# A change to a kernel

A Trainium2 kernel in Tile for eight cores. Each change is traced through the code before it is run; then its result is given, and at the end why.

## The inputs

From the reference program:

~~~python
D_MODEL = 1024
BATCH = 1
SEQ = 256
DEPTH = 2
GRID_W = 64
CTX_LEN = 256
HEAD_DIM = 64
ATTN_WIDTH = D_MODEL // 2
N_HEADS = ATTN_WIDTH // HEAD_DIM
N_KV_HEADS = N_HEADS // 4
GQA_GROUP = N_HEADS // N_KV_HEADS
KV_WIDTH = N_KV_HEADS * HEAD_DIM
ROPE_PAIRS = HEAD_DIM // 4
ROPE_THETA = 10000.0
Q_BLOCK = 128
ATTN_SCALE = HEAD_DIM ** -0.5
LRU_WIDTH = D_MODEL // 4
LRU_BLOCKS = 4
LRU_BLOCK = LRU_WIDTH // LRU_BLOCKS
LRU_CONV_W = 4
LRU_PAD = (2, 1)
LRU_C = 8.0
SC_WIDTH = D_MODEL // 4
SC_CONV_W = 3
SC_PAD = (1, 1)
MIX_WIDTH = ATTN_WIDTH + LRU_WIDTH + SC_WIDTH
IN_WIDTH = ATTN_WIDTH + 2 * KV_WIDTH + 2 * LRU_WIDTH + 3 * SC_WIDTH
D_FF = (8 * D_MODEL // 3 + 127) // 128 * 128
N_MOD = 9
EPS = 1e-6
kernel_name = 'hymba_style_diffusion_hybrid_block'
~~~

The reference program's inputs, by name, type and shape, before any split over the cores:

~~~text
x: bfloat16 [1, 256, 1024]
c: bfloat16 [1, 1024]
ctx: bfloat16 [1, 256, 1024]
c_ctx: bfloat16 [1024]
w_mod: bfloat16 [2, 1024, 9216]
b_mod: bfloat16 [2, 9216]
norm_g: bfloat16 [2, 3, 1024]
w_ffn_in: bfloat16 [2, 2, 1024, 5632]
w_ffn_out: bfloat16 [2, 2, 2816, 1024]
w_in: bfloat16 [2, 1024, 2048]
q_norm_g: bfloat16 [2, 64]
k_norm_g: bfloat16 [2, 64]
lru_conv_w: bfloat16 [2, 4, 256]
lru_conv_b: bfloat16 [2, 256]
lru_wa: bfloat16 [2, 2, 4, 64, 64]
lru_ba: bfloat16 [2, 2, 256]
lru_wx: bfloat16 [2, 2, 4, 64, 64]
lru_bx: bfloat16 [2, 2, 256]
lru_lambda: bfloat16 [2, 2, 256]
sc_conv_w: bfloat16 [2, 3, 256]
sc_conv_b: bfloat16 [2, 256]
grp_norm_g: bfloat16 [2, 1024]
w_out: bfloat16 [2, 1024, 1024]
final_norm_g: bfloat16 [1024]
~~~

## The kernel

This version passes the check below. Parts that the changes do not touch are left out, as marked.

~~~python
import math
import ml_dtypes
import numpy as np
from concourse import mybir
import concourse.bass as bass
from concourse.kernels.custom_comms.mesh import tile_mesh_einops_device
AF = mybir.ActivationFunctionType
OP = mybir.AluOpType
AX = mybir.AxisListType
BF = mybir.dt.bfloat16
F32 = mybir.dt.float32
F16 = mybir.dt.float16
G8 = [list(range(8))]
ALL = ("core_a", "core_b", "hbm")
CL = 44.0
N = 256
HN = 128
DFF = 352
CH = ((0, 128), (128, 128), (256, 96))
TW = 131
MAGIC = 1597463007.0
def input_shard_spec():
    return {
        "w_ffn_out": (None, None, ALL, None),
        "w_out": (None, None, ALL),
    }
# ... lines 27 to 53 left out
def kernel(tc, ins, outs):
# ... lines 55 to 65 left out
    SILU, EXP = "silu_and_others", "natural_log_exp_and_others"
    def load_table(name):
        if table[0] != name:
            nc.scalar.preload_act_table_set(name)
            table[0] = name
    def act(out, in_, func, **kw):
        need = {AF.Exp: "natural_log_exp_and_others", AF.Ln: "natural_log_exp_and_others", AF.Silu: "silu_and_others"}.get(func)
        if need:
            load_table(need)
        i = nc.scalar.activation(out, in_, func, **kw)
        last[0] = i
        return i
    V = nc.vector
    last = [None]
    def mm(*a, **k):
        last[0] = nc.tensor.matmul(*a, **k)
        return last[0]
    ET = mybir.EngineType
    I32 = mybir.dt.int32
    with tc.sbuf_pool(name="w", bufs=1) as wp, tc.sbuf_pool(name="c", bufs=1) as cp, \
# ... lines 86 to 94 left out
        PA = cp.tile([40, 128], BF, name="PA")
        wmA = wp.tile([128, 8, 256], BF, name="wm256")
# ... lines 97 to 100 left out
        bc = cp.tile([128, 392], BF, name="bc")
# ... lines 102 to 104 left out
        xin = [sp.tile([128, 2, 1024], BF, name=f"rx{h}") for h in range(2)]
        xsrc = [ins[nm][0].rearrange("(a p) n -> p a n", p=128) for nm in ("ctx", "x")]
        e(out=xin[0][:], in_=xsrc[0])
        win, wout, wmx, wmo, wmd = {}, {}, {}, {}, {}
# ... lines 109 to 115 left out
        def later(cost, out, in_):
            queue.append((cost, out, in_, key[0]))
# ... lines 118 to 121 left out
        def used(*k):
            uses[k] = uses.get(k, 0) + 1
        def closed(k):
            g = gates.get(k)
            return g is not None and uses.get(g, 0) < (1 if g[0] == "mod" else 2)
        def ensure(k):
            while any(q[3] == k for q in queue):
                issue(next(i for i, q in enumerate(queue) if q[3] == k))
            return arr[k]
        def issue(j):
            cost, o, i_, k = queue.pop(j)
            credit[0] -= cost
            dma[0] = max(dma[0], now[0]) + cost
            arr.setdefault(k, Ev())
            if not any(q[3] == k for q in queue):
                arr[k].t = dma[0] + 2.0
            i = e(out=o, in_=i_)
            if last[0] is not None and now[0] > 0:
                tc.add_manual_dep(i.ins, last[0].ins.name,
                                  mybir.DependencyInfo(mybir.DependencyClass.Sync, mybir.DependencyReason.DATA),
                                  reason="pace")
        def pump(us):
            credit[0] += us
            while credit[0] > 0:
                j = next((j for j, q in enumerate(queue) if not closed(q[3])), None)
                if j is None:
                    credit[0] = 0.0
                    break
                issue(j)
        def load_win(l, f):
            key[0] = ("win", l, f)
            a = wp.tile([128, 8, 704], BF, name="win", bufs=2)
            v = ins["w_ffn_in"][l, f].rearrange("(k p) n -> p k n", p=128)
            for q in range(4):
                ks = slice(q * 2, q * 2 + 2)
                for g in range(2):
                    later(0.55, a[:, ks, g * DFF:(g + 1) * DFF], v[:, ks, bass.ds(pid * DFF + 2816 * g, DFF)])
            win[l, f] = a
        def load_wout(l, f):
            key[0] = ("wou", l, f)
            b = wp.tile([128, 3, 1024], BF, name="wou", bufs=2)
            o = ins["w_ffn_out"][l, f]
            later(0.75, b[:, 0, :], o[0:128])
            later(0.75, b[:, 1, :], o[128:256])
            later(0.6, b[0:96, 2, :], o[256:352])
            wout[l, f] = b
        def load_mod(l, m0, m1, bufs):
            key[0] = ("mod", l, m0)
            n = (m1 - m0) * 128
            t = wp.tile([128, 8, n], BF, name=f"wm{n}", bufs=bufs)
            step = 4 if n < 700 else 2
            for q in range(0, 8, step):
                later(0.36 * n * step / 512, t[:, q:q + step, :], wmv[l][:, q:q + step, bass.ds(1024 * m0 + pid * n, n)])
            wmd[l, m0] = t
        def load_mix(l):
            key[0] = ("mix", l)
            a = wp.tile([128, 8, 384], BF, name=f"wmx{l}")
            b = wp.tile([128, 8, 128], BF, name=f"wmo{l}")
# ... lines 180 to 190 left out
        PR = cp.tile([26, 2, 128], BF, name="PR")
        V.memset(PR[:], 0.0)
        PM = cp.tile([26, 128], BF, name="PM")
        V.memset(PM[:], 0.0)
        do = bass.ds(pid * 128, 128)
        fc = cp.tile([128, 640], F32, name="fc")
        gwt = cp.tile([128, 2, 2, 64], BF, name="gw")
        gw = [gwt[:, :, l] for l in range(2)]
        ocol = bass.ds(odd * 32, 32)
        def p(k, out, in_):
            key[0] = k
            later(0.4, out, in_)
        def params():
# ... lines 204 to 207 left out
            g(out=PM[2:10, 32:64], in_=cw[:, other])
            g(out=PM[10:12, 0:96].rearrange("p (a c) -> p a c", a=3), in_=cwb[:, own].unsqueeze(1).broadcast_to([2, 3, 32]))
            g(out=PM[10:12, 96:128], in_=cwb[:, other])
            g(out=PM[12:14, 64:128].rearrange("p (d c) -> p d c", d=2), in_=ins["lru_ba"][:, :, own])
# ... lines 212 to 224 left out
        load_win(0, 0)
        key[0] = "x1"
        later(1.6, xin[1][:], xsrc[1])
        load_mod(0, 2, 5, 1)
        p("pr", PR[13:22], ins["b_mod"].rearrange("l (m e) -> m l e", m=9)[:, :, do])
        p("pr", PR[22:25], ins["norm_g"].rearrange("l n e -> n l e")[:, :, do])
        p("pr", PR[25:26, 0], ins["final_norm_g"].unsqueeze(0)[:, do])
        load_wout(0, 0)
        key[0] = "par"
# ... lines 234 to 252 left out
        gsel = bc[:, 256:260]
        oneb = bc[:, 260:261]
        idh = cp.tile([128, 128], F16, name="idh")
        sfill = cp.tile([128, N], F16, name="sfill")
        id0 = cp.tile([128, 128], F32, name="id0")
        eps = cp.tile([128, 1], F32, name="eps")
        one = cp.tile([128, 1], F32, name="one")
        cl = cp.tile([128, 1], F32, name="cl")
        PC = cp.tile([128, 2, 26], F32, name="PC")
        PX = cp.tile([128, 2, 13], F32, name="PX")
        PCA = cp.tile([128, 40], F32, name="PCA")
        rbt = [[cp.tile([128, 258], F32, name=f"rb{h}{i}") for i in range(2)] for h in range(2)]
        rbi = [0, 0]
        def small(shape, dt=F32):
            return pS_.tile(shape, dt, name="s")
        PE, ACT, DVE, POOL = "PE", "ACT", "DVE", "POOL"
        class Task:
            def __init__(self, gen, t, pri):
                self.gen, self.ready, self.pri, self.done = gen, t, pri, Ev()
                self.req = None
# ... lines 273 to 275 left out
        slots = {"a": [0.0] * 3, "o": [0.0] * 3, "s": [0.0] * 2}
        def put(tag):
            slots[tag].append(cur[0].ready)
        def spawn(gen):
            t = Task(gen, cur[0].ready if cur[0] else now[0], cur[0].pri if cur[0] else 0)
            tasks.append(t)
            return t.done
        def advance(t):
            cur[0] = t
            try:
                t.req = next(t.gen)
            except StopIteration:
                t.done.t = t.ready
                tasks.remove(t)
        DYN = True
        LA, LB = 0.2, 0.9
# ... lines 292 to 351 left out
        def rsqrt(src, n, scale, tag, half=True):
            v = sp.tile([128, n], F32, name=f"nv{tag}")
            y = sp.tile([128, n], F32, name=f"ny{tag}")
            a = sp.tile([128, n], F32, name=f"na{tag}")
            y16 = sp.tile([128, n], F16, name=f"nz{tag}")
            yield DVE, 0.07
            V.tensor_scalar(v[:], src, 0.5 * scale, 0.5e-6, OP.mult, OP.add)
            yield DVE, 0.07
            V.tensor_scalar(y[:].bitcast(I32), v[:].bitcast(I32), -0.5, MAGIC - 4194304.0, OP.mult, OP.add)
            for it in range(2):
                if n == 2:
# ... lines 363 to 370 left out
                yield DVE, 0.07
                o = y if it == 0 or not half else y16
                V.scalar_tensor_tensor(o[:], a[:], 1.5, y[:], OP.subtract, OP.mult)
            return y16 if half else y
        def bcast_rows(h, y, out):
            yield "s"
            yield PE, 0.13, 0.25
            ps = small([128, N])
            for t in range(2):
                mm(ps[:, t * 128:(t + 1) * 128], y[:, t:t + 1].to_broadcast([128, 128]), idh[:], start=True, stop=True)
            rb = rbt[h][rbi[h] % 2]
            rbi[h] += 1
            yield ACT, 0.26
            act(rb[:, 0:N], ps[:], AF.Copy)
            put("s")
            out.append(rb)
        xr = [None, None]
        gpr, gate, shs = {}, {}, {}
        def mod_mm(w, nt):
            ps = pS_.tile([128, 72, 2], F32, name="s")
            for j in range(nt):
                for k in range(8):
                    mm(ps[:, j, :], w[:, k, j * 128:(j + 1) * 128], c2[:, k, :], start=(k == 0), stop=(k == 7))
            return ps
        def mod_ag(ps, nt, tag):
            sb = sp.tile([128, nt * 2], F32, name=f"ms{tag}")
            V.tensor_copy(sb[:], ps[:, 0:nt, :].rearrange("p t v -> p (t v)"))
            G = sp.tile([128, 8, nt * 2], F32, name=f"mg{tag}")
            tile_mesh_einops_device(tc, G[:], sb[:], repeat="R p f -> S p R f", replica_groups=G8, stream=2)
            return G
        for l in range(2):
            gpr[l] = cp.tile([128, 3, 2], F32, name=f"gpr{l}")
            gate[l] = cp.tile([128, 3, 2], F32, name=f"gate{l}")
            shs[l] = cp.tile([128, 3, 2, 2], F16, name=f"shs{l}")
        def mod_fin(l, G, m0, m1):
            k = m1 - m0
            md = sp.tile([128, k, 2], F32, name=f"md{m0}")
            gv = G[:].rearrange("p r f -> p (r f)").rearrange("p (m r v) -> p m r v", r=8, v=2)
            yield DVE, 0.07
            V.tensor_copy(md[:].unsqueeze(2), gv[:, :, bass.ds(pid, 1), :])
            yield DVE, 0.07
            V.tensor_tensor(md[:], md[:], PC[:, l, 13 + m0:13 + m1].unsqueeze(2).broadcast_to([128, k, 2]), OP.add)
            for m in range(m0, m1):
                n = m // 3
                yield DVE, 0.07, 0.2
                if m % 3 == 0:
                    V.tensor_copy(shs[l][:, n, :, 0], md[:, m - m0])
                elif m % 3 == 1:
                    V.tensor_scalar(gpr[l][:, n], md[:, m - m0], 1.0, PC[:, l, 22 + n:23 + n], OP.add, OP.mult)
                else:
                    V.tensor_scalar(gate[l][:, n], md[:, m - m0], 1.0 if n == 1 else 0.5, None, OP.mult)
        Tb = [None, None]
        def norm_send(h, gcol, sh):
            S = sp.tile([128, TW], F32, name=f"S{h}", bufs=2)
            sq = sp.tile([128, N], BF, name=f"sq{h}")
            yield ACT, 0.31, 0.0
            act(sq[:], xr[h][:], AF.Square)
            yield DVE, 0.33, 0.5
            V.tensor_scalar(S[:, 0:HN].bitcast(F16), xr[h][:], gcol, None, OP.mult)
            if sh is None:
                V.memset(S[:, HN:HN + 1], 0.0)
            else:
                V.tensor_copy(S[:, HN:HN + 1].bitcast(F16), sh)
            yield "s"
            yield PE, 0.1, 0.3
            ps = small([128, 2])
            for t in range(2):
                mm(ps[:, t:t + 1], sq[:, t * 128:(t + 1) * 128], oneb, start=True, stop=True)
            yield DVE, 0.07
            V.tensor_copy(S[:, HN + 1:TW], ps[:])
            put("s")
            T = sp.tile([128, 8, TW], F32, name=f"T{h}", bufs=2)
            if sh is None:
                stop[0] = False
                spawn(filler(9))
            yield POOL, 0.1, 2.5
            tile_mesh_einops_device(tc, T[:], S[:], repeat="R p f -> S p R f", replica_groups=G8, stream=h)
            Tb[h] = T
        def ssum(h, T):
            ss = sp.tile([128, 2], F32, name=f"ssum{h}")
            yield DVE, 0.09
            V.tensor_reduce(ss[:], T[:, :, HN + 1:TW].rearrange("p r t -> p t r"), AX.X, OP.add)
            return ss
        def rb_newton(h, T, out):
            ss = yield from ssum(h, T)
            y = yield from rsqrt(ss[:], 2, 1.0 / 1024, h)
            yield from bcast_rows(h, y, out)
        def rs_table(ss, n, scale, tag):
            lg = sp.tile([128, n], F32, name=f"lg{tag}")
            y = sp.tile([128, n], F16, name=f"yt{tag}")
            yield ACT, 0.1, 0.25
            act(lg[:], ss, AF.Ln, scale=scale, bias=eps[:])
            yield ACT, 0.1, 0.25
            act(y[:], lg[:], AF.Exp, scale=-0.5)
            return y
        def rb_table(h, T, out, after):
            ss = yield from ssum(h, T)
            yield after
            y = yield from rs_table(ss[:], 2, 1.0 / 1024, h)
            yield from bcast_rows(h, y, out)
        rx = [None, None]
        def rhs(T, k):
            if T.dtype == F16:
                return T[:, k, 0:N + 2]
            return T[:, k, 0:HN + 1].bitcast(F16)
        sev = {}
        def to_table(name, after):
            yield after
            yield ACT, 1.3
            load_table(name)
        NOW = Ev()
        NOW.t = 0.0
        def stage(n):
            cur[0].pri = n
        def ffn(l, f, h, rbgen=None, after=None, tail=False):
            sev.setdefault((l, f, h), Ev())
            yield ensure(("win", l, f))
            W = win[l, f]
            T = Tb[h]
            if tail:
                stop[0] = True
            hid = sp.tile([128, 3, N], F16, name=f"hid{h}")
            rbl = []
            rbe = spawn(rbgen(rbl) if rbgen else rb_newton(h, T, rbl))
            z, sg, evs = {}, {}, []
            tags = {}
            pools = {"a": pa, "o": pO, "s": pS_}
            otags = ["a"] * 3 if tail else ["o"] * 3
            def imm(c, g, ps, k0):
                o, m = CH[c]
                for k in range(k0, k0 + 4):
                    mm(ps[0:m], W[:, k, g * DFF + o:g * DFF + o + m], rhs(T, k), start=(k == 0), stop=(k == 7))
            def ev(c, g, ps):
                m = CH[c][1]
                yield rbe
                yield DVE, 0.34
                rb = rbl[0]
                zz = sp.tile([128, 258], F32, name=f"z{g}{h}", bufs=2)
                V.tensor_tensor(zz[0:m], ps[0:m], rb[0:m], OP.mult)
                put(tags[2 * c + g])
                z[c, g] = zz
            def fin(c):
# ... lines 513 to 518 left out
                sg[c] = sp.tile([128, N], F32, name=f"sg{h}", bufs=2)
# ... lines 520 to 524 left out
                yield DVE, 0.4
                V.scalar_tensor_tensor(hid[0:m, c], zz[0:m, 0:N], zz[0:m, N:N + 1], sg[c][0:m], OP.add, OP.mult)
            fins = []
            for c in range(3):
                for g in range(2):
# ... lines 530 to 534 left out
                    ps = pools[tags[i]].tile([128, 258], F32, name=tags[i])
                    for k0 in (0, 4):
                        yield PE, 0.53, 0.53 + k0 * 0.03
                        imm(c, g, ps, k0)
                    evs.append(spawn(ev(c, g, ps)))
                fins.append(spawn(fin(c)))
            used("imm", l, f)
            yield ensure(("wou", l, f))
            WO = wout[l, f]
            pt = sp.tile([128, 8, N], F16, name=f"pt{h}")
            bank = {}
            def omm(j, cs):
                if j not in bank:
                    bank[j] = pools[otags[j]].tile([128, 2, N], F32, name=otags[j])
                for q in range(2):
                    dd = (2 * j + q) * 128
                    for c in cs:
                        o, m = CH[c]
                        mm(bank[j][:, q, :], WO[0:m, c, dd:dd + 128], hid[0:m, c],
                                     start=(c == 0 and q == 0), stop=(c == 2 and q == 1))
            def oev(j):
                if j % 2 == 0:
                    yield ACT, 0.48
                    act(pt[:, 2 * j:2 * j + 2, :], bank[j][:], AF.Copy)
                else:
                    yield DVE, 0.6
                    V.tensor_copy(pt[:, 2 * j:2 * j + 2, :], bank[j][:])
                put(otags[j])
            yield fins[0]
            yield fins[1]
            yield otags[0] + "3"
            for j in range(3):
                yield PE, 0.53, 0.53
                omm(j, (0, 1))
            yield fins[2]
            oe = []
            for j in range(3):
                yield PE, 0.27, 0.27
                omm(j, (2,))
                oe.append(spawn(oev(j)))
            yield "?oas"
            otags.append(cur[0].choice)
            for cs in ((0, 1), (2,)):
                yield PE, 0.27 * len(cs), 0.27 * len(cs)
                omm(3, cs)
            oe.append(spawn(oev(3)))
            used("omm", l, f)
            for v in oe:
                yield v
            yield POOL, 0.1, 2.5
            rx[h] = sp.tile([128, 8, N], F16, name=f"rx{h}")
            tile_mesh_einops_device(tc, rx[h][:], pt[:], rearrange="R P S F -> S P R F", replica_groups=G8, stream=h)
        stop = [False]
        def filler(cap):
            stage(50)
            yield "s"
            w = small([128, N])
            n = 0
            while not stop[0] and n < cap:
                n += 1
                yield PE, 0.45 if n < 10 else 0.23, 0.24
                for _ in range(2):
                    nc.tensor.matmul(w[:], idh[:], sfill[:], start=True, stop=True)
            put("s")
        def post(l, n, h, gcol, sh):
            yield "s"
            yield PE, 1.0, 1.15
            ps = small([128, N])
            for r in range(8):
                mm(ps[:], idh[:], rx[h][:, r, :], start=(r == 0), stop=(r == 7))
            x2 = sp.tile([128, N], F32, name=f"xr{h}", bufs=2)
            yield DVE, 0.4
            V.scalar_tensor_tensor(x2[:], ps[:], gate[l][:, n, h:h + 1], xr[h][:], OP.mult, OP.add)
            put("s")
            xr[h] = x2
            yield from norm_send(h, gcol, sh)
        mc = {}
        s8s = {}
        def mix_consts(l):
            P = PX[:, l, :]
            cd = cp.tile([64, 4, 128], BF, name=f"cd{l}")
            for j in range(4):
                yield DVE, 0.17, 0.17
                V.tensor_scalar(cd[:, j, :], cbm, P[0:64, 1 + j:2 + j], None, OP.mult)
            sd = cp.tile([128, 3, 32], BF, name=f"sd{l}")
            for j in range(3):
                yield DVE, 0.13, 0.13
                V.tensor_scalar(sd[64:96, j, :], idb[64:96, 64:96], P[64:96, 8 + j:9 + j], None, OP.mult)
            pg = cp.tile([128, 128], F16, name=f"pg{l}")
            yield DVE, 0.2, 0.2
            V.tensor_scalar(pg[:], permf, P[:, 0:1], None, OP.mult)
            cg = cp.tile([128, N], F16, name=f"cosg{l}")
            yield DVE, 0.3, 0.3
            V.tensor_scalar(cg[:], cosf, P[:, 0:1], None, OP.mult)
            gb = cp.tile([128, 1], F32, name=f"gb{l}")
            V.tensor_scalar(gb[:], P[:, 6:7], CL, None, OP.add)
            mc[l] = [cd, sd, pg, cg, gb,
                     cp.tile([64, 512], F16, name=f"kT{l}"), cp.tile([128, 4, 64], F16, name=f"v{l}")]
        def lam_consts(l):
            lam = PX[64:128, l, 7:8]
            t1 = sp.tile([128, 4], F32, name=f"lamt{l}")[64:128]
            yield ACT, 0.18, 0.2
            act(t1[:, 0:1], lam, AF.Relu, scale=-1.0)
            act(t1[:, 1:2], lam, AF.Abs)
            yield ACT, 0.09, 0.25
            act(t1[:, 2:3], t1[:, 1:2], AF.Exp, scale=-1.0)
            yield ACT, 0.09, 0.25
            act(t1[:, 3:4], t1[:, 2:3], AF.Ln, bias=1.0)
            yield DVE, 0.07
            s8 = cp.tile([128, 2], F32, name=f"s8{l}")[64:128]
            V.tensor_tensor(t1[:, 0:1], t1[:, 0:1], t1[:, 3:4], OP.add)
            yield DVE, 0.14, 0.3
            V.tensor_scalar(s8[:, 0:1], t1[:, 0:1], -8.0, None, OP.mult)
# ... lines 648 to 650 left out
        ub = [cp.tile([128, N + 3], F16, name=f"ub{h}") for h in range(2)]
        tb = [cp.tile([128, N + 2], F16, name=f"tb{h}") for h in range(2)]
# ... lines 653 to 657 left out
        def mixer(l, h, full, after, tev):
            P = PX[:, l, :]
            cd, sd, pg, cosg, gb, kT, vs = mc[l]
            T = Tb[h]
            yield ensure(("mix", l))
            WM = wmx[l]
            rbl, pin = [], {}
            def inproj(i):
                yield "a"
                ps = pa.tile([128, 258], F32, name="a")
                for k in range(8):
                    if k % 4 == 0:
                        yield PE, 0.53, 0.53 + k * 0.03
                    mm(ps[:], WM[:, k, i * 128:(i + 1) * 128], rhs(T, k), start=(k == 0), stop=(k == 7))
                pin[i] = ps
            z = [sp.tile([128, 258], F32, name=f"z{i}{h}", bufs=2 if i < 2 else 1) for i in range(3)]
            bias = [t[:, N:N + 1] for t in z]
            rbe = spawn(rb_table(h, T, rbl, after))
            uev, vev, gev, ue = Ev(), Ev(), Ev(), Ev()
            U = ub[h]
            Z = sp.tile([128, N], F16, name=f"Z{h}")
            raw = sp.tile([128, N], F32, name=f"raw{h}")
            gq = sp.tile([128, N], F32, name=f"gq{h}")
            G = gq[96:128]
            def lru():
                yield rbe
                yield DVE, 0.34
                V.tensor_tensor(z[1][:], pin[1][:], rbl[0][:], OP.mult)
                put("a")
                yield ACT, 0.4
                act(U[:, 2:N + 2], z[1][:, 0:N], AF.Identity, bias=bias[1])
# ... lines 689 to 691 left out
                pc = pO.tile([128, N], F32, name="o")
                for j in range(4):
                    mm(pc[:], cd[:, j, :], U[0:64, j:j + N], start=(j == 0), stop=(j == 3))
                uc = sp.tile([128, N], F16, name=f"uc{h}")
                yield ACT, 0.36
# ... lines 697 to 699 left out
                pgt = pO.tile([128, N], F32, name="o")
                for i in range(2):
                    mm(pgt[64 * i:64 * i + 64], gw[l][64:128, i], uc[64:128], start=True, stop=True)
                tg = sp.tile([128, N], F32, name=f"tg{h}")
                yield DVE, 0.33
                V.tensor_scalar(tg[:], pgt[:], gb[:], 0.0, OP.add, OP.max)
                put("o")
                yield ACT, 0.4
                act(tg[:], tg[:], AF.Exp, scale=-1.0, bias=cl[:])
                yield ACT, 0.31
                act(tg[:], tg[:], AF.Ln, bias=1.0)
                ii = sp.tile([64, N], F32, name=f"ii{h}")
                aa = sp.tile([64, N], F32, name=f"aa{h}")
                a2 = sp.tile([64, N], F32, name=f"a2{h}")
                xi = sp.tile([64, N], F32, name=f"xi{h}")
# ... lines 715 to 722 left out
                yield DVE, 0.4, 0.0
                V.scalar_tensor_tensor(ii[:], pc[0:64], P[0:64, 5:6], tg[0:64], OP.add, OP.mult)
                put("o")
                yield ACT, 0.31
                act(a2[:], a2[:], AF.Exp, scale=0.5)
# ... lines 728 to 731 left out
                hf = sp.tile([32, N], F32, name=f"hf{h}")
                hb = sp.tile([32, N], F32, name=f"hb{h}")
# ... lines 734 to 737 left out
                yield DVE, 0.6, 0.0
                V.tensor_tensor_scan(hf[:], aa[0:32], xi[0:32], i0, OP.mult, OP.add)
                yield DVE, 0.6
                V.tensor_tensor_scan(hb[:, ::-1], aa[32:64, ::-1], xi[32:64, ::-1], i1, OP.mult, OP.add)
                hst[l] = (hf, hb)
                lev[l, h].t = cur[0].ready
                if full:
                    hs = sp.tile([128, N], F32, name=f"hs{h}")
                    yield DVE, 0.34
                    V.tensor_tensor(hs[96:128], hf[:], hb[:], OP.add)
                    yield gev
                    yield DVE, 0.34
                    V.tensor_tensor(raw[64:96], hs[96:128], G, OP.mult)
            def attn(pe):
# ... lines 752 to 754 left out
                V.tensor_tensor(z[0][:], pin[0][:], rbl[0][:], OP.mult)
                put("a")
                sq = sp.tile([128, N], BF, name=f"sqA{h}")
                yield ACT, 0.4
                act(sq[:], z[0][:, 0:N], AF.Square, bias=bias[0])
                yield "s"
                yield PE, 0.13
                pn = small([128, N])
                mm(pn[:], blkb, sq[:], start=True, stop=True)
                rq = sp.tile([128, N], F32, name=f"rq{h}")
                yield ACT, 0.36
                act(rq[:], pn[:], AF.Ln, bias=eps[:])
                put("s")
                yield ACT, 0.31
                act(rq[:], rq[:], AF.Exp, scale=-0.5)
                zn = sp.tile([128, N], F16, name=f"zn{h}")
                yield DVE, 0.4
                V.scalar_tensor_tensor(zn[:], z[0][:, 0:N], bias[0], rq[:], OP.add, OP.mult)
                qT = sp.tile([64, N], F16, name=f"qT{h}")
                ksl = kT[:, h * N:(h + 1) * N]
# ... lines 775 to 780 left out
                else:
                    yield "s"
                    yield PE, 0.13, 0.2
                    pp = small([128, N])
                    mm(pp[:], pg[:], zn[:], start=True, stop=True)
                    t1 = sp.tile([128, N], F16, name="rt1")
                    t2 = sp.tile([128, N], F16, name="rt2")
# ... lines 788 to 790 left out
                    V.tensor_tensor(t2[:], pp[:], sinf, OP.mult)
                    put("s")
                    yield DVE, 0.2, 0.0
                    V.tensor_tensor(ksl, t1[64:128], t2[64:128], OP.add)
                    yield DVE, 0.2
                    V.tensor_tensor(qT[:], t1[0:64], t2[0:64], OP.add)
                kev[l, h].t = cur[0].ready
                if not full:
# ... lines 799 to 801 left out
                nk = 2 if h == 0 else 4
                po = [None]
                pev = Ev()
                if (l, h) == (1, 1):
                    spawn(filler(999))
                def soft(t):
                    yield "a"
                    yield PE, 0.2
                    pS = pa.tile([128, 512], F32, name="a")
                    mm(pS[:, 0:nk * 128], qT[:, t * 128:(t + 1) * 128], kT[:, 0:nk * 128], start=True, stop=True)
                    st = sp.tile([128, 4], F32, name=f"smx{h}", bufs=2)
                    yield DVE, 0.33 if h == 0 else 0.6
                    V.tensor_reduce(st[:, 1:2], pS[:, 0:nk * 128], AX.X, OP.max, negate=True)
                    pr = sp.tile([128, 512], F16, name=f"prob{h}", bufs=2)
                    yield ACT, 0.5 if h == 0 else 0.66
                    act(pr[:, 0:nk * 128], pS[:, 0:nk * 128], AF.Exp, bias=st[:, 1:2], accum_out=st[:, 2:3])
                    put("a")
                    yield DVE, 0.07
                    V.reciprocal(st[:, 3:4], st[:, 2:3])
                    dg = sp.tile([128, 128], F16, name=f"dg{h}", bufs=2)
                    yield DVE, 0.1
                    V.tensor_scalar(dg[:], idh[:], st[:, 3:4], None, OP.mult)
                    yield "a"
                    yield PE, 0.1 * nk
                    pT = pa.tile([128, 4, 128], F32, name="a")
                    for kt in range(nk):
                        mm(pT[:, kt, :], pr[:, kt * 128:(kt + 1) * 128], dg[:], start=True, stop=True)
                    PT = sp.tile([128, 4, 128], F16, name=f"PT{h}", bufs=2)
                    yield ACT, 0.27 if h == 0 else 0.48
                    act(PT[:, 0:nk], pT[:, 0:nk], AF.Copy)
                    put("a")
                    yield vev
                    if t == 0:
# ... lines 835 to 839 left out
                    if po[0] is None:
                        po[0] = pO.tile([64, N], F32, name="o")
                    for kt in range(nk):
                        mm(po[0][:, t * 128:(t + 1) * 128], vs[:, kt, :], PT[:, kt, :], start=(kt == 0), stop=(kt == nk - 1))
                e0 = spawn(soft(0))
                yield PE, 0.0, 0.1
                e1 = spawn(soft(1))
                yield e0
                yield e1
                yield ACT, 0.27
                act(raw[0:64], po[0][:], AF.Copy)
                put("o")
            def rest(pe):
                yield rbe
                yield pe
                yield DVE, 0.34
                V.tensor_tensor(z[2][:], pin[2][:], rbl[0][:], OP.mult)
                put("a")
                yield ACT, 0.4
                act(Z[:], z[2][:, 0:N], AF.Identity, bias=bias[2])
                def vt():
                    yield "s"
                    yield PE, 0.15
                    pv = small([128, 2, 64], F16)
                    for t in range(2):
                        nc.tensor.transpose(pv[:, t, :], Z[0:64, t * 128:(t + 1) * 128], idh[0:64, 0:64])
                    yield DVE, 0.13
                    V.tensor_copy(vs[:, 2 * h:2 * h + 2, :], pv[:])
                    put("s")
                    vev.t = cur[0].ready
                def gelu():
                    zg = Z[96:128]
                    k0 = 2.0 * math.sqrt(2.0 / math.pi)
                    Q = nc.gpsimd
                    yield POOL, 0.65
                    Q.tensor_tensor(G, zg, zg, OP.mult)
                    yield POOL, 0.38
                    Q.tensor_scalar(G, G, 0.044715 * k0, k0, OP.mult, OP.add)
                    yield POOL, 0.7
                    Q.tensor_tensor(G, G, zg, OP.mult)
                    yield POOL, 0.38
                    Q.tensor_scalar(G, G, CL, 0.0, OP.add, OP.max)
                    yield ACT, 0.4
                    act(G, G, AF.Exp, scale=-1.0, bias=cl[96:128])
# ... lines 884 to 889 left out
                    gev.t = cur[0].ready
                ev_ = spawn(vt())
                if not full:
                    yield ev_
                    return
                yield PE, 0.0, 0.0
                eg = spawn(gelu())
                yield ue
                yield DVE, 0.2
                V.tensor_tensor(tb[h][64:96, 1:N + 1], Z[64:96], U[64:96, 2:N + 2], OP.mult)
                yield "s"
                yield PE, 0.4
                pcs = small([128, N])
                for j in range(3):
                    mm(pcs[96:128], sd[64:96, j, :], tb[h][64:96, j:j + N], start=(j == 0), stop=(j == 2))
                yield DVE, 0.4
                put("s")
                V.scalar_tensor_tensor(raw[96:128], pcs[96:128], P[96:128, 11:12], U[96:128, 2:N + 2], OP.add, OP.mult)
                yield ev_
                yield eg
            yield from inproj(1)
            e1 = spawn(lru())
            pe0, pe2 = Ev(), Ev()
            e0 = spawn(attn(pe0))
            yield from inproj(0)
            pe0.t = cur[0].ready
            e2 = spawn(rest(pe2))
            yield from inproj(2)
            pe2.t = cur[0].ready
# ... lines 919 to 924 left out
            sqm = sp.tile([128, N], BF, name=f"sqm{h}")
            yield ACT, 0.31, 0.0
            act(sqm[:], raw[:], AF.Square)
            M = sp.tile([128, HN + 8], F32, name=f"M{h}")
            yield DVE, 0.26, 0.45
            V.tensor_scalar(M[:, 0:HN].bitcast(F16), raw[:], P[:, 12:13], None, OP.mult)
            yield "s"
            yield PE, 0.1, 0.3
            ps = small([128, 2, 4])
            for t in range(2):
                mm(ps[:, t, :], sqm[:, t * 128:(t + 1) * 128], gsel, start=True, stop=True)
            yield DVE, 0.07
            V.tensor_copy(M[:, HN:HN + 8], ps[:].rearrange("p t g -> p (t g)"))
            put("s")
            MT = sp.tile([128, 8, HN + 8], F32, name=f"pt{h}")
            yield POOL, 0.1, 2.5
            tile_mesh_einops_device(tc, MT[:], M[:], repeat="R p f -> S p R f", replica_groups=G8, stream=h)
            MTb[h] = MT
        def mix_out(l, h, gcol, sh):
            MT = MTb[h]
            ss = sp.tile([128, 8], F32, name=f"ssm{h}")
            yield DVE, 0.14
            V.tensor_reduce(ss[:], MT[:, :, HN:HN + 8].rearrange("p r m -> p m r"), AX.X, OP.add)
            if (l, h) == (0, 1):
                y = yield from rsqrt(ss[:], 8, 1.0, f"m{h}")
            else:
                y = yield from rs_table(ss[:], 8, 1.0, f"m{h}")
            if l == 1:
                spawn(to_table(SILU, NOW))
            se = sp.tile([128, 2, 128], F16, name=f"sse{h}")
            yield DVE, 0.2
            V.tensor_copy(se[:].rearrange("p t (g c) -> p (t g) c", g=4), y[:].unsqueeze(2).broadcast_to([128, 8, 32]))
            yield "s"
            yield PE, 0.13, 0.25
            ps = small([128, N])
            for t in range(2):
                mm(ps[:, t * 128:(t + 1) * 128], se[:, t], idh[:], start=True, stop=True)
            rm = sp.tile([128, N], F16, name=f"rmx{h}")
            yield ACT, 0.26
            act(rm[:], ps[:], AF.Copy)
            put("s")
            mn = sp.tile([128, 8, N], F16, name=f"rx{h}")
            po = None
            for q in range(4):
                yield DVE, 0.34, 0.35
                V.tensor_tensor(mn[:, 2 * q:2 * q + 2], MT[:, 2 * q:2 * q + 2, 0:HN].bitcast(F16),
                                rm[:].unsqueeze(1).broadcast_to([128, 2, N]), OP.mult)
            yield "s"
            yield PE, 1.05
            po = small([128, N])
            for r in range(8):
                mm(po[:], wmo[l][:, r, :], mn[:, r], start=(r == 0), stop=(r == 7))
            x2 = sp.tile([128, N], F32, name=f"xr{h}", bufs=2)
            yield DVE, 0.4
            V.scalar_tensor_tensor(x2[:], po[:], gate[l][:, 1, h:h + 1], xr[h][:], OP.mult, OP.add)
            put("s")
            xr[h] = x2
            yield from norm_send(h, gcol, sh)
        def startup():
            V.memset(sfill[:], 0.0)
            V.memset(eps[:], 1e-6)
            V.memset(one[:], 1.0 + 2.0 ** -23)
            V.memset(cl[:], CL)
            for h in range(2):
                for i in range(2):
                    nc.gpsimd.memset(rbt[h][i][:], 1.0)
                nc.gpsimd.memset(ub[h][:], 0.0)
                nc.gpsimd.memset(tb[h][:], 0.0)
                V.memset(shs[h][:], 0.0)
            ps = small([128, 16], BF)
            nc.tensor.transpose(ps[:], PA[0:16, :], idb[0:16, 0:16])
            act(c2[:].rearrange("p k v -> p v k"), ps[:].rearrange("p (v k) -> p v k", v=2), AF.Silu)
            V.tensor_copy(id0[:], idb)
            V.tensor_copy(idh[:], idb)
            psA = mod_mm(wmA, 2)
            pump(1.2)
            GA = mod_ag(psA, 2, "A")
            params()
            return GA
        def xsquare(h, t, ss):
            junk = sp.tile([128, 1024], BF, name=f"prob{h}", bufs=2)
            act(junk[:], xin[h][:, t, :], AF.Square, accum_out=ss[:, t:t + 1])
        def xsq(h, out):
            if h == 0:
                ss = ss0
            else:
                ss = sp.tile([128, 2], F32, name=f"ssum{h}")
                for t in range(2):
                    yield ACT, 1.05
                    xsquare(h, t, ss)
            y = yield from rsqrt(ss[:], 2, 1.0 / 1024, h)
            yield from bcast_rows(h, y, out)
        def xown(h):
            yield "s"
            yield PE, 0.25
            t = small([128, N], BF)
            for a in range(2):
                nc.tensor.transpose(t[:, a * 128:(a + 1) * 128], xin[h][:, a, bass.ds(pid * 128, 128)], idb)
            yield DVE, 0.33
            xr[h] = sp.tile([128, N], F32, name=f"xr{h}", bufs=2)
            V.tensor_copy(xr[h][:], t[:])
            put("s")
        def xfin(h, fg, fs, tag):
            pool = pO if tag == "o" else pa
            T = sp.tile([128, 8, 2 * TW], F16, name=f"T{h}", bufs=2)
            def part(b, k0, eng):
                for k in range(k0, k0 + 4):
                    src = b[:, k % 4, :]
                    if eng == DVE:
                        yield DVE, 0.26, 0.26
                        V.tensor_scalar(T[:, k, 0:N], src, fg[:, k, h:h + 1], None, OP.mult)
                    else:
                        yield ACT, 0.36, 0.36
                        act(T[:, k, 0:N], src, AF.Copy, scale=fg[:, k, h:h + 1])
                put(tag)
            es = []
            for q in range(2):
                yield tag
                yield PE, 0.8
                t = pool.tile([128, 4, N], BF, name=tag)
                for k in range(4):
                    for a in range(2):
                        kk = 4 * q + k
                        nc.tensor.transpose(t[:, k, a * 128:(a + 1) * 128], xin[h][:, a, kk * 128:(kk + 1) * 128], idb)
                es.append(spawn(part(t, 4 * q, (DVE, ACT)[q])))
            yield DVE, 0.1
            V.memset(T[:, :, N + 1:N + 2], 0.0)
            V.tensor_copy(T[:, :, N:N + 1], fs[:, :, h:h + 1])
            for v in es:
                yield v
            Tb[h] = T
        def modB():
            yield ensure("pr")
            for l in range(2):
                yield "s"
                yield PE, 0.1
                t = small([128, 26], BF)
                nc.tensor.transpose(t[:], PR[:, l, :], idb[0:26, 0:26])
                yield DVE, 0.1
                V.tensor_copy(PC[:, l, :], t[:])
                put("s")
            ensure(("mod", 0, 2))
            yield from mods(0, 2, 5)
        mev = {k: Ev() for k in ((0, 2), (0, 5), (1, 0), (1, 3), (1, 7))}
        def mods(l, m0, m1):
            yield arr.setdefault(("mod", l, m0), Ev())
            n = m1 - m0
            sb = sp.tile([128, 2 * n], F32, name=f"ms{m0}")
            w = wmd[l, m0]
            for j in range(n):
                yield "s"
                yield PE, 0.25
                ps = pS_.tile([128, 2], F32, name="s")
                for k in range(8):
                    mm(ps[:], w[:, k, j * 128:(j + 1) * 128], c2[:, k, :], start=(k == 0), stop=(k == 7))
                yield DVE, 0.07
                V.tensor_copy(sb[:, 2 * j:2 * j + 2], ps[:])
                put("s")
            used("mod", l, m0)
            G = sp.tile([128, 8, 2 * n], F32, name=f"mg{m0}")
# ... lines 1085 to 1088 left out
        def mcols():
            yield ensure("par")
            yield "s"
            yield PE, 0.1
            t = small([128, 26], BF)
            nc.tensor.transpose(t[:], PM[:], idb[0:26, 0:26])
            yield DVE, 0.1
            for l in range(2):
# ... lines 1097 to 1099 left out
                V.tensor_scalar(PX[0:64, l, 0:1], PX[0:64, l, 0:1], 0.125, None, OP.mult)
            put("s")
        pxe = Ev()
        def mconsts():
            yield from mcols()
            yield from mix_consts(0)
            pxe.t = cur[0].ready
            spawn(lams())
        def nrm(l, n, h):
            return gpr[l][:, n, h:h + 1], shs[l][:, n, h]
        def final():
            T = Tb[1]
            ss = yield from ssum(1, T)
            rc = yield from rsqrt(ss[:], 2, 1.0 / 1024, 1, half=False)
            for t in range(2):
                yield "a"
                yield PE, 0.8
                ps = pa.tile([128, 8, 128], F16, name="a")
                for r in range(8):
                    nc.tensor.transpose(ps[:, r, :], T[:, r, t * 64:(t + 1) * 64].bitcast(F16), idh[:])
                od = sp.tile([128, 5, 128], BF, name="od", bufs=2)
                oa = sp.tile([128, 3, 128], BF, name="oa", bufs=2)
# ... lines 1122 to 1131 left out
        def lams():
            yield pxe
            yield sev[0, 0, 1]
            yield ACT, 1.3, 1.3
            load_table(EXP)
            cev[0].t = cur[0].ready
            for l in range(2):
                yield from lam_consts(l)
                lamev[l].t = cur[0].ready
        def stream0(fg, fs):
            spawn(to_table(SILU, mxt[0, 1]))
            spawn(to_table(EXP, sev[1, 0, 1]))
            yield from xfin(0, fg, fs, "o")
            e0 = spawn(xown(0))
            spawn(modB())
            yield from ffn(0, 0, 0, lambda out: xsq(0, out))
            yield e0
# ... lines 1149 to 1151 left out
            stage(2)
            yield from mixer(0, 0, True, cev[0], mxt[0, 0])
            yield mev[0, 5]
            stage(2.5)
# ... lines 1156 to 1168 left out
        def stream1(fg, fs):
            yield ensure("x1")
            yield from xfin(1, fg, fs, "o")
            e0 = spawn(xown(1))
            spawn(mconsts())
            yield from ffn(0, 0, 1, lambda out: xsq(1, out))
            yield e0
# ... lines 1176 to 1178 left out
            stage(3)
            yield from mixer(0, 1, True, cev[0], mxt[0, 1])
            yield mev[0, 5]
            stage(3.5)
# ... lines 1183 to 1192 left out
            yield from post(1, 0, 1, *nrm(1, 1, 1))
            yield from mixer(1, 1, True, sev[1, 0, 1], mxt[1, 1])
            yield mev[1, 7]
            yield from mix_out(1, 1, *nrm(1, 2, 1))
            yield from ffn(1, 1, 1, tail=True)
            yield from post(1, 2, 1, PC[:, 0, 25:26], None)
            yield from final()
        def stream2():
            yield mev[0, 2]
            yield from mods(0, 5, 9)
            yield from mods(1, 0, 3)
            stage(20)
            yield from mix_consts(1)
            yield from mods(1, 3, 7)
            yield from mods(1, 7, 9)
        with tc.manual_schedule(engines={ET.PE, ET.Activation, ET.DVE}):
            c2 = cp.tile([128, 8, 2], F16, name="c2")
            GA = startup()
            pump(4.5)
            ss0 = sp.tile([128, 2], F32, name="ssum0")
# ... lines 1213 to 1218 left out
            fg = sp.tile([128, 8, 2], F32, name="fg")
            fs = sp.tile([128, 8, 2], F32, name="fs")
# ... lines 1221 to 1229 left out
~~~

## The check

Each version is built for the chip and then run in the instruction-level simulator with its race detector on. The run must end, and the outputs must be finite and agree with the reference within bounds. A version can fail by a data race, a semaphore race, a deadlock, NaN or inf, wrong values, a read of memory that it has not written, or a refusal by the build. The simulator fills memory that was never written with NaN and refuses most reads of bytes that still belong to an earlier tile. Tile gives a tile its slot at its first write; tiles of one tag take their slots in the order in which the code first writes them, while other ready work may be reordered; a deadlock over slots is found when the kernel is built.

## Change 1, to the kernel above

~~~diff
--- before.py
+++ after.py
@@ -420,25 +420,43 @@
                 else:
                     V.tensor_scalar(gate[l][:, n], md[:, m - m0], 1.0 if n == 1 else 0.5, None, OP.mult)
         Tb = [None, None]
-        def norm_send(h, gcol, sh):
+        def resid(h, gate_col, gcol, sh, half):
             S = sp.tile([128, TW], F32, name=f"S{h}", bufs=2)
             sq = sp.tile([128, N], BF, name=f"sq{h}")
-            yield ACT, 0.31, 0.0
-            act(sq[:], xr[h][:], AF.Square)
-            yield DVE, 0.33, 0.5
-            V.tensor_scalar(S[:, 0:HN].bitcast(F16), xr[h][:], gcol, None, OP.mult)
+            x1 = xr[h]
+            x2 = sp.tile([128, N], F32, name=f"xr{h}", bufs=2)
+            xr[h] = x2
+            yield DVE, 0.05, 0.0
             if sh is None:
                 V.memset(S[:, HN:HN + 1], 0.0)
             else:
                 V.tensor_copy(S[:, HN:HN + 1].bitcast(F16), sh)
+            es = []
             yield "s"
-            yield PE, 0.1, 0.3
-            ps = small([128, 2])
+            ps = small([128, N + 2])
+            def scaled(c):
+                yield DVE, 0.14, 0.25
+                V.tensor_scalar(S[:, 0:HN].bitcast(F16)[:, c], x2[:, c], gcol, None, OP.mult)
+            def update(c):
+                yield DVE, 0.22
+                V.scalar_tensor_tensor(x2[:, c], ps[:, c], gate_col, x1[:, c], OP.mult, OP.add)
+                es.append(spawn(scaled(c)))
+                yield ACT, 0.22
+                act(sq[:, c], x2[:, c], AF.Square)
             for t in range(2):
-                mm(ps[:, t:t + 1], sq[:, t * 128:(t + 1) * 128], oneb, start=True, stop=True)
+                c = slice(t * 128, (t + 1) * 128)
+                yield from half(ps, c)
+                es.append(spawn(update(c)))
+            yield es[0]
+            yield es[1]
+            yield PE, 0.06, 0.2
+            for t in range(2):
+                mm(ps[:, N + t:N + t + 1], sq[:, t * 128:(t + 1) * 128], oneb, start=True, stop=True)
             yield DVE, 0.07
-            V.tensor_copy(S[:, HN + 1:TW], ps[:])
+            V.tensor_copy(S[:, HN + 1:TW], ps[:, N:N + 2])
             put("s")
+            for v in es:
+                yield v
             T = sp.tile([128, 8, TW], F32, name=f"T{h}", bufs=2)
             if sh is None:
                 stop[0] = False
@@ -597,17 +615,11 @@
                     nc.tensor.matmul(w[:], idh[:], sfill[:], start=True, stop=True)
             put("s")
         def post(l, n, h, gcol, sh):
-            yield "s"
-            yield PE, 1.0, 1.15
-            ps = small([128, N])
-            for r in range(8):
-                mm(ps[:], idh[:], rx[h][:, r, :], start=(r == 0), stop=(r == 7))
-            x2 = sp.tile([128, N], F32, name=f"xr{h}", bufs=2)
-            yield DVE, 0.4
-            V.scalar_tensor_tensor(x2[:], ps[:], gate[l][:, n, h:h + 1], xr[h][:], OP.mult, OP.add)
-            put("s")
-            xr[h] = x2
-            yield from norm_send(h, gcol, sh)
+            def half(ps, c):
+                yield PE, 0.53, 0.62
+                for r in range(8):
+                    mm(ps[:, c], idh[:], rx[h][:, r, c], start=(r == 0), stop=(r == 7))
+            yield from resid(h, gate[l][:, n, h:h + 1], gcol, sh, half)
         mc = {}
         s8s = {}
         def mix_consts(l):
@@ -964,22 +976,15 @@
             act(rm[:], ps[:], AF.Copy)
             put("s")
             mn = sp.tile([128, 8, N], F16, name=f"rx{h}")
-            po = None
-            for q in range(4):
-                yield DVE, 0.34, 0.35
-                V.tensor_tensor(mn[:, 2 * q:2 * q + 2], MT[:, 2 * q:2 * q + 2, 0:HN].bitcast(F16),
-                                rm[:].unsqueeze(1).broadcast_to([128, 2, N]), OP.mult)
-            yield "s"
-            yield PE, 1.05
-            po = small([128, N])
-            for r in range(8):
-                mm(po[:], wmo[l][:, r, :], mn[:, r], start=(r == 0), stop=(r == 7))
-            x2 = sp.tile([128, N], F32, name=f"xr{h}", bufs=2)
-            yield DVE, 0.4
-            V.scalar_tensor_tensor(x2[:], po[:], gate[l][:, 1, h:h + 1], xr[h][:], OP.mult, OP.add)
-            put("s")
-            xr[h] = x2
-            yield from norm_send(h, gcol, sh)
+            def half(ps, c):
+                for q in range(4):
+                    yield DVE, 0.21, 0.3
+                    V.tensor_tensor(mn[:, 2 * q:2 * q + 2, c], MT[:, 2 * q:2 * q + 2, 0:HN].bitcast(F16)[:, :, c],
+                                    rm[:, c].unsqueeze(1).broadcast_to([128, 2, 128]), OP.mult)
+                    yield PE, 0.14, 0.0 if q < 3 else 0.25
+                    for r in (2 * q, 2 * q + 1):
+                        mm(ps[:, c], wmo[l][:, r, :], mn[:, r, c], start=(r == 0), stop=(r == 7))
+            yield from resid(h, gate[l][:, 1, h:h + 1], gcol, sh, half)
         def startup():
             V.memset(sfill[:], 0.0)
             V.memset(eps[:], 1e-6)
~~~

### Trace

**Step 1. The hunks in order.**
- Hunk 1 replaces `norm_send` with `resid(h, gate_col, gcol, sh, half)`. It touches `S{h}`, `sq{h}`, `xr{h}`, one "s" tile of `[128, N + 2]` F32, a list `es`, and new spawned tasks `update(c)` and `scaled(c)`.
- Hunk 2 makes `post` supply a `half` closure: eight identity matmuls over 128 columns into `ps[:, c]`.
- Hunk 3 makes `mix_out` supply a `half` closure with four DVE multiplies into `mn` and four pairs of matmuls with `wmo[l]`, per column half.

**Step 2. Space and shape of the PSUM tile.** `ps = small([128, N + 2])` is 258 F32, so 1032 bytes, inside one 2 KiB bank. Columns 0:128, 128:256, 256 and 257 are disjoint. `S[:, 0:HN].bitcast(F16)` has 256 F16 columns, and `c` is 0:128 or 128:256. `S[:, HN + 1:TW]` is columns 129:131, two wide, matching `ps[:, N:N + 2]`. All shapes agree.

**Step 3. Accumulation groups in the shared bank.** Could a `start=True` in half 1 spoil half 0? Half 0 issues r = 0..7, ending with `stop=(r == 7)`, before `yield from half(ps, c)` returns for t = 0. Half 1 then opens at r = 0. The Trainium skill's page on PSUM says `first_mm` clears bits over the whole 2 KiB bank but leaves data, and that matmuls start and complete in program order. Half 0 is finished, so its sum stays readable. The two square-sum columns open last, each a single matmul. The order of `yield from` closes this one.

**Step 4. PE writes half 1 while DVE reads half 0 in the same bank.** These are accesses of two engines to one tile's bank. Tile serialises same-bank pairs of two engines within a tensor, so a collision does not arise. The cost is lost overlap only.

**Step 5. Operands and `xr`.** `V.scalar_tensor_tensor(x2[:, c], ps[:, c], gate_col, x1[:, c], ...)` has one PSUM tensor input, one SBUF tensor and a pointer scalar, with F32 output in SBUF. The `mn` multiply has two SBUF inputs on 128 partitions starting at 0. Both are legal. `x1 = xr[h]` is captured before `xr[h] = x2`, and `bufs=2` leaves the old tile alive beside the new one.

**Step 6. "s" slots.** The long holder is now `resid`, from `yield "s"` to `put("s")`. Neither `half` closure nor `update` nor `scaled` asks for an "s" slot, so a holder never waits for a second one. With the filler holding the other slot, other requests wait until `put("s")`. No cycle shows in the printed lines.

**Step 7. Who writes `sq` before the square-sum matmuls?** The removed code ran one `act(sq[:], ...)` in the same generator, ahead of the matmuls. Now `act(sq[:, c], x2[:, c], AF.Square)` sits in `update(c)`, after its DVE yield, and the consumer relies on these lines:

`yield es[0]`
`yield es[1]`
`yield PE, 0.06, 0.2`
`mm(ps[:, N + t:N + t + 1], sq[:, t * 128:(t + 1) * 128], oneb, ...)`

The intent is that `es[0]` is update(0) and `es[1]` is update(1). But `es` is also appended to from inside `update`: `es.append(spawn(scaled(c)))`. Which entry gets index 1?

**Step 8. The trips of the loop in `mix_out`.** At t = 0, `half` runs and then `es.append(spawn(update(c)))` gives es = [update0]. `spawn` hands the task `cur[0].ready`, so update0 becomes eligible for DVE at the same model time T0 at which `resid` goes on to half 1, with the same priority.

Half 1 is not a single request. For q = 0 it yields DVE 0.21 with latency 0.3, emits, then yields PE 0.14. For q = 1, 2, 3 it repeats. That is about 1.45 model microseconds across eight yields. Update0 has been ready on DVE since T0 and needs 0.22. Half 1's DVE request for q = 1 is ready only around T0 + 0.3, and q = 3 around T0 + 0.9, so update0 has long gaps and an earlier ready time. The grant loop falls in the omitted lines 292 to 351, so its tie rule is unseen, but only passing over an older request of equal priority for three further DVE requests would avoid this.

When update0 is granted DVE it emits its `scalar_tensor_tensor` and at once executes `es.append(spawn(scaled(c)))`. So es = [update0, scaled0]. Only after q = 3 does the loop append update1, giving es = [update0, scaled0, update1]. Thus `es[1]` is scaled0.

**Step 9. Consequence.** Let half 1 become ready at T1. Update0 and scaled0 are probably done by then, or finish shortly after. Both waits pass. `resid` then requests PE at about T1. Update1 still has to obtain DVE for 0.22 at T1 and only then ACT for the square of columns 128:256, so its `act` cannot be emitted before about T1 + 0.22. PE has nothing that must hold the request back. The matmul with t = 1 reading `sq[:, 128:256]` is therefore emitted before the `act` that writes those columns.

Does Tile save it? Dependencies come from the access history in emitted order. A read emitted ahead of the write gets no read-after-write edge, and the later `act` becomes an ordinary write after read. `sq` is a fresh tile whose slot began with the write of columns 0:128. Columns 128:256 hold bytes of an earlier `sq{h}` tile or untouched bytes. The read is of memory this tile never wrote.

**Step 10. `post`, for completeness.** There half 1 has one yield, `PE, 0.53, 0.62`, made at the same ready time as update0's DVE request. If PE is granted first, update1 is appended at index 1 and the order is right. If update0 is granted first, scaled0 takes index 1 and the same early read follows. The printed lines leave that tie open.

**Step 11. The rest.** The tail `for v in es: yield v` waits for whatever is in `es`, so the send of `S` should follow both scaled halves, including late appends made while the list is being walked. The copy `ps[:, N:N + 2]` follows its matmuls in the same generator. These places do not rescue step 9.

**Step 12. Weighing.** The bank, the groups, the slots and the operands hold up. The index into a list that a second writer extends does not: in `mix_out` the second wait lands on scaled0, and the square-sum matmul reads half of `sq` before it is written. The forecast is a refused read of unwritten or earlier-tile bytes, ahead of any wrong values it would cause. The remaining doubt is the unseen grant order.

Verdict before the run: it reads memory that it has not written, or goes out of bounds (chance of passing: 10 in 100).

### Result

The version read memory that it had not written, or went out of bounds.

~~~text
concourse.bass_interp.WorkerFailure: Worker process crashed during simulation: 1 (exit code 1), 2 (exit code 1), 3 (exit code 1), 4 (exit code 1), 5 (exit code 1), 6 (exit code 1), 8 (exit code 1)
Worker 1 raised RuntimeError: Attempt to read data for sbuf tensor sq0_1192 (id: 192) accessed memory that's potentially conflicting with
- sq0_609 (line 425, id: 98)
~~~

## Trying a fix

Steps 8 and 9 found this. Worker 1's read names sq0_1192 (id 192), whose bytes conflict with sq0_609 (id 98), made by the same `sq` line 425. Only update(0) and its scaled(0) were waited for. The repair must wait for both updates, through a list of their own.

~~~diff
--- before.py
+++ after.py
@@ -432,5 +432,5 @@
             else:
                 V.tensor_copy(S[:, HN:HN + 1].bitcast(F16), sh)
-            es = []
+            es, us = [], []
             yield "s"
             ps = small([128, N + 2])
@@ -447,7 +447,7 @@
                 c = slice(t * 128, (t + 1) * 128)
                 yield from half(ps, c)
-                es.append(spawn(update(c)))
-            yield es[0]
-            yield es[1]
+                us.append(spawn(update(c)))
+            for v in us:
+                yield v
             yield PE, 0.06, 0.2
             for t in range(2):
~~~

Each update finishes only after its `act` on `sq` is emitted, so both halves are written before the first square-sum matmul, for `post` and `mix_out` alike. By then both scaled tasks are in `es`, and its final loop still covers the writes of `S`. No tile or slot is added, and neither update asks for an "s" slot. What remains is a fault that the crash hid, perhaps in the split accumulation or the unseen scheduler lines; that weighs little. Chance of passing: 90 in 100.

The patched version passed the check.

The pass bears out that waiting for both updates closes the refused read, in `post` and `mix_out` alike since both call `resid`. This cures the fault; the patched version was not run on a chip. The split into halves stays, and `es` still holds the send back for both scaled halves. That the second wait had landed on scaled(0) rests on a grant order in left-out lines, and the pass does not show which caller failed.

## Why change 1 failed

The deciding rule is stated with the check and shown by the message: most reads are refused while the bytes still belong to an earlier tile, this matmul's among them. Before the change one `act(sq[:], xr[h][:], AF.Square)` wrote the whole tile in the same generator, ahead of both matmuls, so no wait was needed.

A chip would be harmed as well: by the code, the emitted read precedes the write it needs, so the second half's sum of squares would come from stale values (not run).

The trace in hindsight. Steps 7 to 9 decided it, and the message settles what step 9 left open beside "untouched bytes": the bytes held an earlier tile.

Step 11 holds: in the failing version update(1) is itself in `es` and appends its scaled task before it is done, so the closing loop, which also walks late appends, makes the send follow both scaled halves.

Steps 8 and 10 rested on the grant rule in left-out lines. The failure and the pass together bear out that some update was granted early, but not in which caller, since the message does not name one.

To carry over. When one operation is split into spawned halves whose waits index a shared list, check every append to that list, including those made inside the spawned tasks, before trusting what an index refers to.
